# A change to a kernel

A Trainium2 kernel in raw Bass. Each change is traced through the code before it is run; then its result is given, and at the end why.

## The inputs

From the reference program:

~~~python
D_MODEL = 1024
BATCH = 1
SEQ = 1024
DEPTH = 1
CTX_LEN = 256
GRID_W = 64
ROPE_THETA = 10000.0
NORM_EPS = 1e-6
Q_BLOCK = 128
A_HEADS = 4
A_HEAD_DIM = 64
A_WIDTH = A_HEADS * 2 * A_HEAD_DIM
B_HEADS = 8
B_NOPE = 64
B_ROPE = 32
B_VDIM = 64
B_Q_RANK = 256
B_KV_RANK = 128
B_WIDTH = B_HEADS * B_VDIM
MIX_WIDTH = A_WIDTH + B_WIDTH
IN_WIDTH = 3 * A_WIDTH + B_Q_RANK + B_KV_RANK + B_ROPE
SPLIT_POINTS = (A_WIDTH, 2 * A_WIDTH, 3 * A_WIDTH, 3 * A_WIDTH + B_Q_RANK,
                3 * A_WIDTH + B_Q_RANK + B_KV_RANK)
FFN_HIDDEN = -(-8 * D_MODEL // (3 * 256)) * 256
HEAD_DIM = 128
DN_HEADS = D_MODEL // 256
DN_WIDTH = DN_HEADS * HEAD_DIM
CONV_WIDTH = 4
CHUNK = 64
SWA_GROUPS = ((128, 1), (512, 4), (2048, 16))
N_GROUPS = 3
SWA_HEADS = D_MODEL // 256
SWA_WIDTH = SWA_HEADS * HEAD_DIM
ROPE_DIM = HEAD_DIM // 4
ROPE_THETA_2 = 500000.0
N_BRANCHES = 2
EPS = 1e-6
NEG_INF = -1e30
IN_COLS = sum(IN_SIZES)
_drawn_inputs = setup_inputs
def setup_inputs(seed=0):
    out = dict(first_inputs(seed))
    for name, value in second_inputs(seed + 1).items():
        if name != "x":
            out[name + "_2"] = value
    return out
def setup_inputs(seed=0):
    import zlib
    import numpy as np
    out = dict(_drawn_inputs(seed))
    spreads = {}
    factors = {'b_ada': 4.157,
     'q_a_norm': 8.0,
     'kv_a_norm': 8.0,
     'w_q_up': 2.717,
     'diff_lambda': 4.982,
     'diff_subln': 5.815,
     'norm_w_2': 5.251,
     'dn_dt_bias_2': 8.0,
     'dn_norm_w_2': 8.0,
     'q_norm_w_2': 8.0,
     'k_norm_w_2': 8.0}
    for name, (base, spread) in spreads.items():
        noise = np.random.default_rng([zlib.crc32(name.encode()), seed]).standard_normal(out[name].shape)
        drawn = base * np.exp(spread * noise) if base else spread * noise
        out[name] = __import__('jax').numpy.asarray(drawn.astype(out[name].dtype))
    for name, factor in factors.items():
        out[name] = (out[name] * factor).astype(out[name].dtype)
    return out
~~~

## The kernel

This version passes the check below. Parts that the changes do not touch are left out, as marked.

~~~python
import math
from contextlib import ExitStack
import numpy as np
import concourse.bass as bass
from concourse import mybir
F32 = mybir.dt.float32
F32R = mybir.dt.float32r
ALU = mybir.AluOpType
ACT = mybir.ActivationFunctionType
AX_X = mybir.AxisListType.X
ds = bass.ds
P = 128
D = 1024
KT = D // P
LAT, CTX = 1024, 256
TOK = LAT + CTX
NQ = LAT // P
NKEY = TOK // P
BANK = 512
EPS = 1e-6
A_HEADS, B_HEADS = 4, 8
# ... lines 22 to 26 left out
SCALE_A = 64.0 ** -0.5
SCALE_B = 96.0 ** -0.5
# ... lines 29 to 32 left out
LEVELS = 7
# ... lines 34 to 64 left out
    for lv in range(1, LEVELS):
# ... lines 66 to 108 left out
def build(nc, t):
    ctx = ExitStack()
    sem = lambda name: ctx.enter_context(nc.semaphore(name))
# ... lines 112 to 146 left out
    k_a = at("k_a", A0 + 4096, A_HEADS, TOK)
# ... lines 148 to 159 left out
    qs = at("qs", A0 + 27392, 2, LAT)
    st_a = at("st_a", A0 + 29440, 32)
    st_m = at("st_m", A0 + 29472, 2, 2)
# ... lines 163 to 165 left out
    st_x = at("st_x", A0 + 29640, 2, 2)
# ... lines 167 to 206 left out
    rs_d = at("rs_d", A0 + 14336, 2, LAT)
# ... lines 208 to 250 left out
    ps = ctx.enter_context(nc.psum_tensor("ps", [P, 8 * BANK], F32))
    bank = lambda b, n=BANK: ps[:, b * BANK:b * BANK + n]
# ... lines 253 to 261 left out
    dve_step, act_step = sem("dve_step"), sem("act_step")
# ... lines 263 to 288 left out
    dve_did, dve_link, dve_enter, dve_leave = chain(nc.vector, dve_step)
    act_did, act_link, act_enter, act_leave = chain(nc.scalar, act_step)
    norm_squared, norm_summed, norm_rooted, norm_scaled, norm_rounded, norm_finished = (
        sem(f"norm_{n}") for n in ("squared", "summed", "rooted", "scaled", "rounded", "finished"))
    norm_pieces = [0, 0]
    def norm(x, nk, pieces, u, rs, gain, shift, hi, lo, out=None):
        before, before_split = norm_pieces
        norm_pieces[0] += len(pieces)
        norm_pieces[1] += 0 if out is not None else len(pieces)
        def view(a, o, n):
            return a[:, :, o:o + n] if nk > 1 else a[:, o:o + n].rearrange("p (k n) -> p k n", k=1)
        def norm_act(act):
            for p, (o, n, which) in enumerate(pieces):
                if p:
                    act.wait_ge(norm_finished, before + p)
                nc.scalar.activation(u[:, 0:nk, 0:n], view(x, o, n), ACT.Square)\
                    .then_inc(norm_squared, 1)
                act.wait_ge(norm_summed, before + p + 1)
                act_link(nc.scalar.activation(rs[:, 0:n], bank(0, n), ACT.Ln, bias=eps_col[:, 0:1], scale=1.0 / nk))
# ... lines 308 to 315 stand in the diff
                if p:
                    pe.wait_ge(norm_rooted, before + p)
                for k in range(nk):
                    last = nc.tensor.matmul(bank(0, n), ones_mean, u[:, k, 0:n], start=k == 0, stop=k == nk - 1)
                last.then_inc(norm_summed, 1)
# ... lines 321 to 342 stand in the diff
    norm1_act, norm1_pe, norm1_dve, norm1_before = norm(xt5, KT, latp + [(1024, 256, 1)], n_u, n_rs, lambda k, w: ada_1[:, 8 + k, w:w + 1],
                 lambda k, w: ada[:, k, w:w + 1], h_hi, h_lo)
    norm_cq_act, norm_cq_pe, norm_cq_dve, norm_cq_before = norm(cq, 2, latp, nb_u, nb_rs, lambda k, w: pcol[:, ROW_AT["q_a_norm"] + k:ROW_AT["q_a_norm"] + k + 1],
                   None, cq_hi, cq_lo)
    norm_kv_act, norm_kv_pe, norm_kv_dve, norm_kv_before = norm(ckv, 1, latp + [(1024, 256, 0)], nb_u, nb_rs,
                   lambda k, w: pcol[:, ROW_AT["kv_a_norm"]:ROW_AT["kv_a_norm"] + 1], None, ckv_hi, ckv_lo)
# ... lines 349 to 354 left out
    def gemm(pe, m, s, hi, lo, pieces, first=None):
        pe.wait_ge(w_split[s], m + 1)
        for k in range(KT):
            for n_pass, (w, a) in enumerate(((w_hi, hi), (w_hi, lo), (w_lo, hi))):
                for b, o, n in pieces:
# ... lines 360 to 367 left out
    q_staged, scores_ready, maxed, e_ready = sem("q_staged"), sem("scores_ready"), sem("maxed"), sem("e_ready")
# ... lines 369 to 389 left out
    S = lambda *names: [sem(n) for n in names]
# ... lines 391 to 400 left out
    A_TILES = A_HEADS * NQ
    y_mm, y_masked, z_mm, tt_new, t_new, uw_kept, ws_mm, v_new_ready = (
        scores_ready, maxed, e_ready, mixed, turned, pt_act, o_mm, o_kept)
# ... lines 404 to 424 left out
    def _(sp):
# ... lines 426 to 440 left out
        sp.dma_start(lam_in[:, :, :, :].rearrange("p a b n -> p (a b n)"),
                     t["diff_lambda"].rearrange("l a n -> l (a n)").broadcast_to([P, 256])).then_inc(small_in, 16)
        sp.dma_start(alog[:, :], t["dn_a_log_2"].broadcast_to([P, 4])).then_inc(small_in, 16)
        sp.dma_start(dtb[:, :], t["dn_dt_bias_2"].broadcast_to([P, 4])).then_inc(small_in, 16)
# ... lines 445 to 507 left out
        sp.wait_ge(norm_finished, norm_f_before + 2)
# ... lines 509 to 538 left out
    def _(pool):
# ... lines 540 to 544 left out
        def split_chunk(m, s, raw, hi, lo, loaded, used, rounded, split):
# ... lines 546 to 551 left out
            nc.gpsimd.tensor_tensor(flat(lo), flat(raw), flat(hi).bitcast(F32), ALU.subtract)\
# ... lines 553 to 570 left out
    def _(act):
# ... lines 572 to 574 left out
        nc.scalar.activation(pcol[:, 0:N_ROWS], bank(6, N_ROWS), ACT.Copy)
        nc.scalar.activation(pcol[:, CONV_AT:CONV_AT + 48], bank(7, 48), ACT.Copy).then_inc(pcol_ready, 1)
# ... lines 577 to 579 left out
        with act.Fori(0, 5) as i:
            for s in range(2):
                act.wait_ge(x_turned[s], i + 1)
                nc.scalar.activation(xt5[:, 0:4, ds(i * 256 + s * P, P)],
                                     bank(2 * s).rearrange("p (k n) -> p k n", k=4), ACT.Copy).then_inc(xt_act[s], 1)
# ... lines 585 to 588 left out
        for m, keys, n0 in ((M_Q, False, 0), (M_K, True, 2)):
            with act.Fori(0, 2) as i:
                for s in range(2):
                    act.wait_ge(w_done[s], i + m + 1)
                    act.wait_ge(rope_done[s], i + n0 + FREE)
                    if keys:
                        nc.scalar.activation(k_a[:, ds(i * 2 + s, 1), LAT:TOK], bank(3 * s + 2, CTX).rearrange("p (k n) -> p k n", k=1), ACT.Copy)
                    nc.scalar.activation(rope_tmp[:, s, :], bank(3 * s, LAT), ACT.Copy).then_inc(tmp_full[s], 1)
        meet(act, "proj_q")
        with act.Fori(0, 2) as i:
            for s in range(2):
                act.wait_ge(w_done[s], i + M_V + 1)
                nc.scalar.activation(v_tmp[:, s, :], bank(3 * s, TOK), ACT.Copy).then_inc(v_full[s], 1)
        meet(act, "proj_v")
        for s in range(2):
            act.wait_ge(w_done[s], M_C + 1)
            nc.scalar.activation(cq[:, s, :], bank(3 * s, LAT), ACT.Copy).then_inc(c_kept, 1)
        for s, dst in enumerate((ckv[:, :], kr[0:BD, :])):
            act.wait_ge(w_done[s], M_C + 2)
            nc.scalar.activation(dst, ps[0:BD if s else P, 3 * s * BANK:3 * s * BANK + TOK], ACT.Copy)
# ... lines 609 to 611 left out
            nc.scalar.activation(sq_junk[:, qt % 2, :], att[:, qt, ds(h * P, P)], ACT.Square, accum_out=st_a[:, ds(h * NQ + qt, 1)])
        with act.Fori(0, A_HEADS) as h:
            def take_transposes(qt):
                act.wait_ge(turned, h * NQ + qt + 1)
                nc.scalar.activation(pt[:, :], ps[:, 5 * BANK:5 * BANK + TOK], ACT.Copy).then_inc(pt_act, 1)
            for qt in range(NQ):
                if qt:
                    take_transposes(qt - 1)
                act.wait_ge(maxed, h * NQ + qt + 1)
                for w in range(2):
                    last = nc.scalar.activation(e_a[:, qt % 2, w, :], ps[:, w * TOK:(w + 1) * TOK], ACT.Exp,
                                                bias=st_m[:, qt % 2, w:w + 1], scale=SCALE_A,
                                                accum_out=st_s[:, qt % 2, w:w + 1])
                last.then_inc(e_ready, 1)
                if qt >= 2:
                    square_output(h, qt - 2)
            take_transposes(NQ - 1)
            for qt in range(NQ - 2, NQ):
# ... lines 630 to 633 left out
        act.wait_ge(norm_finished, norm_cq_before + 2)
        norm_kv_act(act)
        act.wait_ge(norm_finished, norm_kv_before + 3)
        nc.scalar.activation(qup_hi[:, :, :], qup_raw[:, :, :], ACT.Copy)
        nc.scalar.activation(kvup_hi[:, :], kvup_raw[:, :], ACT.Copy).then_inc(up_hi, 1)
        meet(act, "prep_b")
        for g in range(2):
            for h in range(4):
# ... lines 642 to 645 left out
                nc.scalar.activation(tmp_b[0:BD, h % 2, :], ps[0:BD, 0:LAT], ACT.Copy).then_inc(qb_tmp, 1)
                act.wait_ge(kb_mm, n + 1)
                nc.scalar.activation(k_b[0:NOPE, h, :], ps[0:NOPE, 4 * BANK:4 * BANK + TOK], ACT.Copy).then_inc(kb_kept, 1)
            meet(act, f"heads_b{g}")
            with act.Fori(0, 4) as h:
                act.wait_ge(b_kept, h * NQ + g * 32 + FREE)
                nc.scalar.activation(qs_b[0:BD, :], q_b[0:BD, ds(h, 1), :].rearrange("p k n -> p (k n)"), ACT.Copy)\
                    .then_inc(qb_staged, 1)
                def take_transposes(qt):
                    for j, (k0, k1, t0) in enumerate(((1024, 1280, (2 + 3 * (qt % 2)) * BANK + 256),
                                                      (0, 512, 6 * BANK), (512, 1024, 7 * BANK))):
                        act.wait_ge(b_turned, h * 24 + g * 96 + qt * 3 + j + 1)
                        nc.scalar.activation(pt_b[:, k0:k1], ps[:, t0:t0 + k1 - k0], ACT.Copy).then_inc((b_pt2, b_pt0, b_pt1)[j], 1)
                for qt in range(NQ):
# ... lines 660 to 664 left out
                    nc.scalar.activation(e_b[:, qt % 2, :], bank(b, TOK), ACT.Exp, bias=st_b[:, qt % 2, 0:1],
                                         scale=SCALE_B, accum_out=st_b[:, qt % 2, 1:2]).then_inc(b_e, 1)
                take_transposes(NQ - 1)
            meet(act, f"attn_b{g}")
        act_link(nc.scalar.activation(st_a[:, :], st_a[:, :], ACT.Ln, bias=eps_col[:, 0:1], scale=1.0 / P))
        nc.scalar.activation(st_a[:, :], st_a[:, :], ACT.Exp, scale=-0.5).then_inc(cat_scaled, 1)
        for f in range(KT):
            s = f % 2
            act.wait_ge(cat_taken[s], f // 2 + 1)
            nc.scalar.activation(cat_hi[:, f, :], cat_t[:, s, :], ACT.Copy).then_inc(cat_rounded[s], 1)
# ... lines 675 to 678 left out
        def gate_and_round(i):
# ... lines 680 to 683 left out
            for s in range(2):
                act.wait_ge(wd_done[1], i)
                act.wait_ge(up_mixed[s], i + 1)
                nc.scalar.activation(hid_hi[:, s, :], hid[:, s, :], ACT.Copy).then_inc(hid_rounded[s], 1)
# ... lines 688 to 692 left out
        act.wait_ge(norm_finished, norm_f_before + 2)
# ... lines 694 to 696 left out
        with act.Fori(0, 6) as i:
            for s in range(2):
                act.wait_ge(w_done[s], i + M_DN + 1)
                act.wait_ge(conv_done[s], i + CAT_PAIRS)
                nc.scalar.activation(conv_in[:, s, PAD:PAD + LAT], bank(2 * s, LAT), ACT.Copy).then_inc(conv_full[s], 1)
# ... lines 702 to 706 left out
            for s in range(2):
                act.wait_ge(w_done[s], i + M_DN + 7)
                nc.scalar.activation(dn[:, ds(i * 2 + s, 1), :].rearrange("p k n -> p (k n)"), bank(2 * s, LAT), ACT.Silu)\
                    .then_inc(z_kept[s], 1)
        act.wait_ge(ba_in, 16)
# ... lines 712 to 727 stand in the diff
        act.wait_ge(g_abs, 1)
        nc.scalar.activation(g_e[:, :, :], g_e[:, :, :], ACT.Exp, scale=-1.0).then_inc(gb_exp, 1)
        act.wait_ge(g_one, 1)
        nc.scalar.activation(g_e[:, :, :], g_e[:, :, :], ACT.Ln).then_inc(gb_exp, 1)
        meet(act, "dn_l2")
        flat = lambda a: a[:, :, :].rearrange("p h n -> p (h n)")
        def root_output(c):
# ... lines 735 to 737 left out
            act_link(last)
            act_link(nc.scalar.activation(o_ss[:, :], o_ss[:, :], ACT.Ln, bias=eps_col[:, 0:1], scale=1.0 / P))
            nc.scalar.activation(o_ss[:, :], o_ss[:, :], ACT.Exp, scale=-0.5).then_inc(od_rooted, 1)
        def delta_chunk(c, first):
            act.wait_ge(kv_turned, c + FREE)
            act.wait_ge(ops_ready, c + FREE)
            nc.scalar.activation(st_qkv[:, :, :], qkv[:, :, ds(c * P, P)], ACT.Copy).then_inc(staged, 1)
# ... lines 745 to 752 left out
            nc.scalar.activation(flat(tm), bank(7), ACT.Copy).then_inc(t_kept, 1)
            act.wait_ge(uw_mm, c + 1)
            nc.scalar.activation(flat(u_s), bank(3), ACT.Copy)
            nc.scalar.activation(flat(w_t), bank(4), ACT.Copy).then_inc(uw_kept, 1)
        delta_chunk(0, True)
        with act.Fori(1, NQ) as c:
            act_enter(c - 1, 2)
            delta_chunk(c, False)
            act_leave(2, NQ - 1)
        root_output(NQ)
        meet(act, "delta")
        with act.Fori(0, DN) as h:
            act_enter(h, 6)
            def root(j):
                act.wait_ge(qk_mm, h * 6 + j + 1 + B_HEADS)
                act.wait_ge(qk_done, h * 6 + j + B_HEADS)
                act_link(nc.scalar.activation(rs_s[:, :], bank(4, LAT), ACT.Ln, bias=eps_col[:, 0:1]))
                nc.scalar.activation(rs_s[:, :], rs_s[:, :], ACT.Exp, scale=-0.5).then_inc(qk_rooted, 1)
            act.wait_ge(so_kept, h * NQ + B_TILES + FREE)
            for c in range(10):
                s = c % 2
                act.wait_ge(w_done[s], h * 5 + M_SWA + c // 2 + 1)
                if c < 6:
# ... lines 776 to 778 left out
                    nc.scalar.activation(tmp_s[:, s, :], bank(2 * s, LAT), ACT.Copy, scale=pcol[:, norm_w:norm_w + 1])
                    nc.scalar.activation(sq_s[:, s, :], bank(2 * s, LAT), ACT.Square).then_inc(qk_in, 1)
                elif c < 9:
# ... lines 782 to 785 left out
                    nc.scalar.activation(tmp_s[:, s, :], bank(2 * s, LAT), ACT.Copy).then_inc(vs_in, 1)
# ... lines 787 to 791 left out
            for n in range(NQ):
# ... lines 793 to 797 left out
                for b in range(1, BATCHES[n], 2):
                    act.wait_ge(s_turned, h * ALL_BATCHES + sum(BATCHES[:n]) + b + 1 + B_TILES)
                    w = min(BANK, width - b * BANK)
                    nc.scalar.activation(pt_s[:, 1, 0:w], bank(5, w), ACT.Copy).then_inc(pt_odd, 1)
# ... lines 802 to 809 left out
        nc.scalar.activation(dn_hi[:, :, :], dn[:, :, :], ACT.Copy).then_inc(split_hi, 1)
        nc.scalar.activation(sw_hi[:, :, :], sw[:, :, :], ACT.Copy).then_inc(split_hi, 1)
        meet(act, "split2")
        with act.Fori(0, 4) as i:
            for s in range(2):
                act.wait_ge(merged[s], i + 1 + FFN_PAIRS)
                nc.scalar.activation(m_hi[:, ds(i * 2 + s, 1), :].rearrange("p k n -> p (k n)"), m_t[:, s, :], ACT.Copy)\
# ... lines 817 to 819 left out
        with act.Fori(0, 4) as i:
            for s in range(2):
                act.wait_ge(y_turned[s], i + 1 + DOWNS)
                act.wait_ge(y_stored[s], i * 16 + FREE)
                nc.scalar.activation(y_t[:, s, :, :].rearrange("p q n -> p (q n)"), bank(4 + 2 * s, LAT), ACT.Copy)\
# ... lines 825 to 830 left out
    def _(dve):
        nc.vector.memset(eps_col[:, :], EPS)
        dve.wait_ge(small_in, 48)
        dve_link(nc.vector.tensor_tensor(lam_prod[:, :, :], lam_in[:, :, 0, :], lam_in[:, :, 1, :], ALU.mult))
        nc.vector.tensor_reduce(lam_e[:, :], lam_prod[:, :, :], AX_X, ALU.add).then_inc(lam_summed, 1)
# ... lines 836 to 842 left out
        def add_ada_bias(m0, m1, products):
            dve_link(nc.vector.tensor_tensor(ada[:, m0:m1, :], products.rearrange("p (m w) -> p m w", w=2),
                                             pcol[:, m0:m1].rearrange("p (m w) -> p m w", w=1).broadcast_to([P, m1 - m0, 2]),
                                             ALU.add))
            nc.vector.tensor_scalar(ada_1[:, m0:m1, :], ada[:, m0:m1, :], 1.0, None, ALU.add)
# ... lines 848 to 853 left out
        for m, dst, n0 in ((M_Q, q_a, 0), (M_K, k_a, 2)):
            with dve.Fori(0, 2) as i:
                dve_enter(i, 4)
                for s in range(2):
                    out = dst[:, ds(i * 2 + s, 1), 0:LAT].rearrange("p k n -> p (k n)")
                    dve.wait_ge(tmp_full[s], i + n0 + 1)
                    dve_link(nc.vector.tensor_tensor(out, rope_tmp[:, s, :], cos_a[:, :], ALU.mult))
                    dve.wait_ge(rot_done[s], i + n0 + 1)
                    dve_link(nc.vector.tensor_tensor(rope_tmp[:, s, :], bank(3 * s, LAT), sin_a[:, :], ALU.mult))
                    nc.vector.tensor_tensor(out, out, rope_tmp[:, s, :], ALU.add).then_inc(rope_done[s], 1)
                dve_leave(4, 2)
        meet(dve, "proj_q")
        with dve.Fori(0, 2) as i:
            for s in range(2):
                dve.wait_ge(v_turned[s], i + 1)
                nc.vector.tensor_copy(v_a[:, :, ds(i * 256 + s * P, P)],
                                      bank(3 * s, TOK).rearrange("p (t n) -> p t n", n=P)).then_inc(v_kept[s], 1)
        meet(dve, "proj_v")
        dve.wait_ge(lam_exp, 1)
        nc.vector.scalar_tensor_tensor(minus_lam[:, :], lam_e[:, 1:2], -LAM_INIT, lam_e[:, 0:1], ALU.add, ALU.subtract)
        meet(dve, "proj_c")
# ... lines 875 to 881 stand in the diff
                last = nc.vector.tensor_copy(qs[a:b, w, :], q_a[a:b, ds(h, 1), :].rearrange("p k n -> p (k n)"))
            last.then_inc(q_staged, 1)
            def take_output(qt):
                dve.wait_ge(o_mm, h * NQ + qt + 1 + FREE)
                nc.vector.tensor_scalar(att[:, qt, ds(h * P, P)], ps[:, 7 * BANK + 256:7 * BANK + 384], st_r[:, qt % 2, 0:1],
# ... lines 887 to 894 stand in the diff
                dve_link(nc.vector.tensor_scalar(st_c[:, s, :], st_r[:, s, 1:2], st_s[:, s, 0:1], minus_lam[:, 0:1], ALU.mult, ALU.mult))
                nc.vector.scalar_tensor_tensor(prob[:, s, :], e_a[:, s, 1, :], st_c[:, s, :], e_a[:, s, 0, :],
                                               ALU.mult, ALU.add).then_inc(mixed, 1)
# ... lines 898 to 904 stand in the diff
        norm_cq_dve(dve)
        norm_kv_dve(dve)
        dve.wait_ge(up_hi, 1)
        nc.vector.tensor_tensor(qup_lo[:, :, :], qup_raw[:, :, :], qup_hi[:, :, :].bitcast(F32), ALU.subtract)
        nc.vector.tensor_tensor(kvup_lo[:, :], kvup_raw[:, :], kvup_hi[:, :].bitcast(F32), ALU.subtract).then_inc(up_split, 1)
        dve.wait_ge(kr_rot, 1)
        r = slice(NOPE, BD)
        dve_did(nc.vector.tensor_tensor(tmp_b[r, 0, :], ps[r, 4 * BANK:6 * BANK], sin_b[r, :], ALU.mult))
        dve_link(nc.vector.tensor_tensor(kr[r, 0:LAT], kr[r, 0:LAT], cos_b[r, :], ALU.mult))
        dve_link(nc.vector.tensor_tensor(kr[r, 0:LAT], kr[r, 0:LAT], tmp_b[r, 0, :], ALU.add))
# ... lines 915 to 918 left out
        for g in range(2):
            for h in range(4):
# ... lines 921 to 923 left out
                dve_link(nc.vector.tensor_tensor(q_b[0:BD, h, :], tmp_b[0:BD, h % 2, :], cos_b[0:BD, :], ALU.mult))
                dve.wait_ge(qb_rot, n + 1)
                dve_link(nc.vector.tensor_tensor(tmp_b[0:BD, h % 2, :], ps[0:BD, 2 * BANK:4 * BANK], sin_b[0:BD, :], ALU.mult))
                nc.vector.tensor_tensor(q_b[0:BD, h, :], q_b[0:BD, h, :], tmp_b[0:BD, h % 2, :], ALU.add).then_inc(qb_done, 1)
            meet(dve, f"heads_b{g}")
            with dve.Fori(0, 4) as h:
                dve_enter(h, 2 * NQ)
                def take_output(qt):
                    s = qt % 2
                    dve.wait_ge(b_e, h * NQ + g * 32 + qt + 1 + FREE)
                    dve_link(nc.vector.reciprocal(st_b[:, s, 3:4], st_b[:, s, 1:2]))
                    dve.wait_ge(b_av, h * NQ + g * 32 + qt + 1)
                    t0 = (2 + 3 * s) * BANK
                    nc.vector.tensor_scalar(att[:, qt, ds(h * 64 + 512 + g * 256, 64)], ps[:, t0:t0 + 64], st_b[:, s, 3:4], None, ALU.mult)\
                        .then_inc(b_kept, 1)
                for qt in range(NQ):
                    s, n = qt % 2, h * NQ + g * 32 + qt
                    dve.wait_ge(b_scores, n + 1)
                    dve_link(nc.vector.tensor_reduce(st_b[:, s, 2:3], bank(3 * s, TOK), AX_X, ALU.max))
# ... lines 943 to 946 left out
                dve_leave(2 * NQ, 4)
            meet(dve, f"attn_b{g}")
        dve.wait_ge(cat_scaled, 1)
        for qt in range(NQ):
            a = att[:, qt, 0:512].rearrange("p (h n) -> p h n", h=A_HEADS)
            last = nc.vector.tensor_tensor(a, a, st_a[:, :].rearrange("p (h q w) -> p h q w", q=NQ, w=1)[:, :, qt, :]
                                           .broadcast_to([P, A_HEADS, P]), ALU.mult)
        last.then_inc(att_ready, 1)
        for f in range(KT):
# ... lines 956 to 962 left out
            nc.vector.tensor_tensor(cat_lo[:, f, :], cat_t[:, s, :], cat_hi[:, f, :].bitcast(F32), ALU.subtract)
# ... lines 964 to 974 left out
        def add_down(i):
            for f in range(KT):
# ... lines 977 to 981 left out
                nc.vector.scalar_tensor_tensor(xt[:, f, :], bank(4 + 2 * s, LAT), ada[:, 40 + f, 0:1], xt[:, f, :],
                                               ALU.mult, ALU.add).then_inc(down_added[s], 1)
# ... lines 984 to 999 left out
        dve.wait_ge(norm_finished, norm_f_before + 2)
# ... lines 1001 to 1021 left out
        nc.vector.tensor_tensor(w_ba_lo[:, :, :], w_ba[:, :, :], w_ba_hi[:, :, :].bitcast(F32), ALU.subtract).then_inc(ba_split, 1)
# ... lines 1023 to 1025 left out
        for f0, scale in ((0, SCALE_S), (2, 1.0)):
            with dve.Fori(0, 2) as i:
                for s in range(2):
                    dve.wait_ge(d_rooted[s], i + f0 + 1 + V_PAIRS + FREE)
                    x = qkv[:, ds(i * 2 + 2 * f0 + s, 1), :].rearrange("p k n -> p (k n)")
                    nc.vector.scalar_tensor_tensor(x, x, scale, rs_d[:, s, :], ALU.mult, ALU.mult).then_inc(d_scaled[s], 1)
        per_head = lambda a: a[:, :].rearrange("p (c n) -> p c n", c=1).broadcast_to([P, 8, 4])
        dve.wait_ge(ba_kept, 1)
        dve_link(nc.vector.tensor_tensor(g_x[:, :, :], gb[:, :, 4:8], per_head(dtb), ALU.add))
        nc.vector.scalar_tensor_tensor(g_e[:, :, :], g_x[:, :, :], -1.0, g_x[:, :, :], ALU.mult, ALU.max).then_inc(g_abs, 1)
        dve.wait_ge(gb_exp, 1)
        nc.vector.tensor_scalar(g_e[:, :, :], g_e[:, :, :], 1.0, None, ALU.add).then_inc(g_one, 1)
        dve_link(nc.vector.tensor_scalar(beta[:, :, :], beta[:, :, :], 1.0, None, ALU.add))
        nc.vector.reciprocal(beta[:, :, :], beta[:, :, :])
        dve.wait_ge(gb_exp, 2)
        dve_link(nc.vector.scalar_tensor_tensor(g_x[:, :, :], g_x[:, :, :], 0.0, g_e[:, :, :], ALU.max, ALU.add))
# ... lines 1042 to 1045 left out
        over_heads = lambda m: m.rearrange("p (h n) -> p h n", h=1).broadcast_to([P, DN, P])
        over_cols = lambda a: a.rearrange("p (h n) -> p h n", n=1).broadcast_to([P, DN, P])
# ... lines 1048 to 1057 left out
        def delta_chunk(c, first):
# ... lines 1059 to 1062 left out
            dve_link(nc.vector.tensor_copy(g_c[:, :], bank(2, 4)))
            dve_did(tt_(tail[:, :], in_heads(0)[:, :, P - 1], g_c[:, :], ALU.subtract))
            dve_link(tt_(gx[:, :, :], over_cols(g_c[:, :]), in_heads(0), ALU.subtract))
# ... lines 1066 to 1069 left out
            dve_link(tt_(dc[:, :, :], dc[:, :, :], over_heads(tri), ALU.mult))
            dve_did(tt_(beta_eg[:, :], g_st[:, 4:8], e_gc[:, :], ALU.mult))
            dve_link(tt_(flat(db), bank(1), flat(dc), ALU.mult))
            dve.wait_ge(kk_mm, c + 1)
            dve_link(tt_(flat(u_t), bank(3), flat(db), ALU.mult))
            dve_link(tt_(ym[:, :, :], u_t[:, :, :], over_heads(level[0]), ALU.mult))
            tt_(tt[:, :, :], over_heads(ident), ym[:, :, :], ALU.subtract).then_inc(tt_first, 1)
# ... lines 1077 to 1081 left out
            tt_(ktail[:, :, :], in_heads(5), over_cols(tail[:, :]), ALU.mult)
            tt_(vbeta[:, :, :], in_heads(6), over_cols(g_st[:, 4:8]), ALU.mult)
            tt_(qg[:, :, :], st_qkv[:, 0:4, :], eg[:, :, :], ALU.mult).then_inc(ops_ready, 1)
            tt_(s_dec[:, :, :], state[:, :, :], over_cols(eg[:, :, P - 1]), ALU.mult)
            for lv in range(1, LEVELS):
                n = c * 2 * (LEVELS - 1) + 2 * (lv - 1)
# ... lines 1088 to 1094 stand in the diff
                    dve.wait_ge(z_mm, n + g + 1 + A_TILES + FREE)
                    if lv < LEVELS - 1:
                        tt_(two_heads(tm, g), two_heads(tm, g), product(3 * g + 2, g), ALU.subtract).then_inc(t_new, 1)
                    tt_(two_heads(tt, g), two_heads(tt, g), product(3 * g + 1, g), ALU.subtract).then_inc(tt_new, 1)
            dve.wait_ge(uw_kept, c + 1 + A_TILES)
            dve.wait_ge(ws_mm, c + 1 + A_TILES + FREE)
            tt_(flat(v_new), flat(u_s), bank(5), ALU.subtract).then_inc(v_new_ready, 1)
            dve.wait_ge(state_mm, c + 1)
            tt_(flat(state), flat(s_dec), bank(7), ALU.add).then_inc(state_new, 1)
        delta_chunk(0, True)
        with dve.Fori(1, NQ) as c:
            dve_enter(c - 1, 8)
            delta_chunk(c, False)
            dve_leave(8, NQ - 1)
# ... lines 1109 to 1112 left out
        with dve.Fori(0, DN) as h:
            dve_enter(h, 6 * 3 + NQ * 3)
            def rotate(j):
                dst, s = (q_s if j < 3 else k_s)[:, j % 3, :], j % 2
                dve.wait_ge(qk_mm, h * 6 + j + 1 + B_HEADS)
                dve_link(nc.vector.tensor_tensor(dst, tmp_s[:, s, :], cos_s[:, :], ALU.mult))
                dve_link(nc.vector.tensor_tensor(sq_s[:, s, :], bank(6, LAT), sin_s[:, :], ALU.mult))
                dve_link(nc.vector.tensor_tensor(dst, dst, sq_s[:, s, :], ALU.add))
                dve.wait_ge(qk_rooted, h * 6 + j + 1 + B_HEADS)
                nc.vector.tensor_tensor(dst, dst, rs_s[:, :], ALU.mult).then_inc(qk_done, 1)
# ... lines 1123 to 1127 left out
            def take_output(n):
                s, m = n % 2, h * NQ + n
                dve.wait_ge(s_exp, m + 1 + B_TILES + FREE)
                dve_link(nc.vector.reciprocal(st_w[:, s, 6:7], st_w[:, s, 5:6]))
# ... lines 1132 to 1137 left out
            for n in range(NQ):
# ... lines 1139 to 1142 left out
                for g in range(3):
                    w = min(n + 1, SPAN[g]) * P
                    m0 = STRIP[g] + SPAN[g] * P - w
                    last = nc.vector.tensor_tensor_reduce(
                        out=s_m[:, s, col:col + w], in0=ps[:, col:col + w], in1=mask[:, m0:m0 + w], scale=SCALE_S,
                        scalar=-3.0e38, op0=ALU.add, op1=ALU.max, accum_out=st_w[:, s, g:g + 1])
                    col += w
                dve_link(last)
                dve_link(nc.vector.tensor_reduce(st_w[:, s, 3:4], st_w[:, s, 0:3], AX_X, ALU.max))
# ... lines 1152 to 1162 left out
        for k, (lo, src, hi) in enumerate(((dn_lo, dn, dn_hi), (sw_lo, sw, sw_hi))):
# ... lines 1164 to 1167 left out
        with dve.Fori(0, 4) as i:
            dve_enter(i, 4)
            for s in range(2):
# ... lines 1171 to 1174 left out
                nc.vector.tensor_tensor(m_t[:, s, :], m_t[:, s, :], row(gates, f + 8), ALU.add).then_inc(merged[s], 1)
# ... lines 1176 to 1179 left out
        with dve.Fori(0, 4) as i:
            for s in range(2):
# ... lines 1182 to 1184 left out
                nc.vector.tensor_tensor(y_f[:, s, :], bank(2 * s, LAT), x_piece[:, s, :], ALU.add).then_inc(y_added[s], 1)
    @block.tensor
    def _(pe):
        def turn(dst, src, n=P):
            return nc.tensor.transpose(dst, src, ident[0:n, 0:n])
# ... lines 1190 to 1193 left out
        def turn_x(i):
            for s in range(2):
# ... lines 1196 to 1198 left out
                for k in range(KT):
                    last = turn(ps[:, 2 * s * BANK + k * P:2 * s * BANK + (k + 1) * P], x_tile[:, s, k * P:(k + 1) * P])
# ... lines 1201 to 1205 left out
        with pe.Fori(0, 2) as i:
            for s in range(2):
                pe.wait_ge(ada_in[s], i * 16 + 16)
                for m in range(4):
                    for k in range(KT):
                        last = nc.tensor.matmul(ps[:, ds(i * 16 + 6 * BANK + s * 8 + m * 2, 2)], ada_w[:, s, k, m * P:(m + 1) * P],
# ... lines 1212 to 1218 left out
        for m, pieces, n0 in ((M_Q, two, 0), (M_K, three, 2)):
            with pe.Fori(0, 2) as i:
                for s in range(2):
                    pe.wait_ge(rope_done[s], i + n0 + FREE)
                    gemm(pe, i + m, s, h_hi, h_lo, pieces(3 * s))
# ... lines 1224 to 1229 left out
        with pe.Fori(0, 2) as i:
# ... lines 1231 to 1233 left out
            for s in range(2):
                pe.wait_ge(v_full[s], i + 1)
                for kt in range(NKEY):
                    last = turn(ps[:, 3 * s * BANK + kt * P:3 * s * BANK + (kt + 1) * P], v_tmp[:, s, kt * P:(kt + 1) * P])
# ... lines 1238 to 1240 left out
            gemm(pe, M_C, s, h_hi, h_lo, two(3 * s))
        pe.wait_ge(c_kept, 2)
        for s in range(2):
            gemm(pe, M_C + 1, s, h_hi, h_lo, three(3 * s))
        meet(pe, "proj_c")
# ... lines 1246 to 1260 stand in the diff
                pe.wait_ge(o_kept, n + FREE)
                for kt in range(NKEY):
                    last = turn(ps[:, 5 * BANK + kt * P:5 * BANK + (kt + 1) * P], prob[:, qt % 2, kt * P:(kt + 1) * P])
                last.then_inc(turned, 1)
                pe.wait_ge(pt_act, n + 1)
                pe.wait_ge(ada_in[qt % 2], h * 64 + (qt // 2 + 3) * 16)
                for k in range(KT):
                    last = nc.tensor.matmul(ps[:, ds(h * 16 + 7 * BANK + 384 + qt * 2, 2)], ada_w2[:, qt % 2, k, :],
                                            silu_c[:, k, :], start=k == 0, stop=k == KT - 1)
                last.then_inc(ada_used[qt % 2], 1)
                for kt in range(NKEY):
                    last = nc.tensor.matmul(ps[:, 7 * BANK + 256:7 * BANK + 384], pt[:, kt * P:(kt + 1) * P],
# ... lines 1273 to 1284 left out
        for b in range(2):
            last = nc.tensor.matmul(ps[0:BD, (4 + b) * BANK:(5 + b) * BANK], rot_b[0:BD, 0:BD], kr[0:BD, b * BANK:(b + 1) * BANK],
# ... lines 1287 to 1289 left out
        pe.wait_ge(norm_finished, norm_kv_before + 3)
# ... lines 1291 to 1298 left out
        for g in range(2):
            for h in range(4):
# ... lines 1301 to 1303 left out
                for k in range(2):
                    for n_pass, (w, a) in enumerate(((qup_hi, cq_hi), (qup_hi, cq_lo), (qup_lo, cq_hi))):
                        for b in range(2):
                            last = nc.tensor.matmul(ps[0:BD, b * BANK:(b + 1) * BANK], w[:, k, n * BD:(n + 1) * BD],
# ... lines 1308 to 1320 left out
                for b in range(2):
                    last = nc.tensor.matmul(ps[0:BD, (2 + b) * BANK:(3 + b) * BANK], rot_b[0:BD, 0:BD],
# ... lines 1323 to 1408 left out
        pe.wait_ge(norm_finished, norm3_before + 2)
# ... lines 1410 to 1419 left out
        for qt in range(NQ):
            for k in range(KT):
                for n_pass, (w, a) in enumerate(((w_ba_hi, h2_hi), (w_ba_hi, h2_lo), (w_ba_lo, h2_hi))):
                    last = nc.tensor.matmul(ps[:, 7 * BANK + qt * 8:7 * BANK + qt * 8 + 8], a[:, k, qt * P:(qt + 1) * P],
# ... lines 1424 to 1434 left out
        def per_head(b, lhs, rhs, which=range(DN)):
            for h in which:
# ... lines 1437 to 1446 left out
        def delta_chunk(c, first):
            pe.wait_ge(g_staged, c + 1)
            per_head(0, lambda h: g_st[:, h:h + 1].broadcast_to([P, P]), lambda h: tri)
            per_head(1, lambda h: g_st[:, 4 + h:5 + h].broadcast_to([P, P]), lambda h: ident)
# ... lines 1451 to 1466 left out
            pe.wait_ge(t_kept, c + 1)
            pe.wait_ge(ops_ready, c + 1 + FREE)
            for lv in range(1, LEVELS):
                for g in range(2):
                    if lv > 1:
                        pe.wait_ge(t_new, c * 2 * (LEVELS - 2) + 2 * (lv - 2) + g + 1 + A_TILES)
                    per_head(3 * g, of(u_t), of(tm), pairs[g]).then_inc(y_mm, 1)
                for g in range(2):
                    pe.wait_ge(y_masked, c * 2 * (LEVELS - 1) + 2 * (lv - 1) + g + 1 + A_TILES)
                    last = per_head(3 * g + 1, of(ym), of(tt), pairs[g])
                    if lv < LEVELS - 1:
                        last = per_head(3 * g + 2, of(tt), of(ym), pairs[g])
                    last.then_inc(z_mm, 1)
            pe.wait_ge(tt_new, c * 2 * (LEVELS - 1) + 2 * (LEVELS - 1) + A_TILES)
            per_head(3, of(tt), of(vbeta))
            per_head(4, of(kbg), of(tt)).then_inc(uw_mm, 1)
            pe.wait_ge(uw_kept, c + 1 + A_TILES)
            pe.wait_ge(state_new, c + FREE)
            per_head(5, of(w_t), of(state)).then_inc(ws_mm, 1)
            pe.wait_ge(v_new_ready, c + 1 + A_TILES + FREE)
# ... lines 1487 to 1496 left out
        with pe.Fori(0, DN) as h:
            def after(c):
# ... lines 1499 to 1507 left out
                elif c < 9:
# ... lines 1509 to 1511 left out
                    for q in range(NQ):
                        last = turn(ps[:, 4 * BANK + q * P:4 * BANK + (q + 1) * P], tmp_s[:, s, q * P:(q + 1) * P])
# ... lines 1514 to 1523 left out
            def scores(n):
                pe.wait_ge(s_masked, h * NQ + n + B_TILES)
                for g, kt, col in window_tiles(n):
                    last = nc.tensor.matmul(ps[:, col:col + P], q_s[:, g, n * P:(n + 1) * P], k_s[:, g, kt * P:(kt + 1) * P],
                                            start=True, stop=True)
                last.then_inc(s_mm, 1)
            def attend(n):
# ... lines 1531 to 1533 left out
                def turn_batch(b):
                    for j in range(4 * b, min(4 * b + 4, len(tiles))):
                        last = turn(ps[:, (4 + b % 2) * BANK + (j % 4) * P:(4 + b % 2) * BANK + (j % 4 + 1) * P],
# ... lines 1537 to 1571 left out
        with pe.Fori(0, 4) as i:
            for s in range(2):
                pe.wait_ge(w_split[s], i + M_BRANCH + 1)
                pe.wait_ge(merged[s], i + FFN_PAIRS)
                for k in range(KT):
                    hi, lo = (dn_hi, dn_lo) if k < 4 else (sw_hi, sw_lo)
# ... lines 1578 to 1608 left out
~~~

## The check

Each version is built for the chip and then run in the instruction-level simulator with its race detector on. The run must end, and the outputs must be finite and agree with the reference within bounds. A version can fail by a data race, a semaphore race, a deadlock, NaN or inf, wrong values, a read of memory that it has not written, or a refusal by the build. The simulator fills memory that was never written with NaN and refuses most reads of bytes that still belong to an earlier tile. The race detector takes semaphore waits and drains, with what follows from them, as order. Queue order serves between TensorE's matmuls and transposes, except in the row-tile case below; on another engine it does not order a compute instruction's write after an earlier compute instruction's read, whatever the distance. It also counts as data races, when nothing orders them, two engines on one PSUM bank and 32-partition quadrant, reads included; two matmuls from different row tiles of one tiling mode into one bank and quadrant; and two Pool instructions in which different Q7 cores both read or both write the same 16 partitions, the cores being counted from each operand's start partition. A wait on an engine's compute instruction covers its earlier compute instructions. Most reads of SBUF or PSUM bytes last written under another tensor's name are refused, padding included.

## Change 1, to the kernel above

~~~diff
--- before.py
+++ after.py
@@ -308,8 +308,12 @@
                 nc.scalar.activation(rs[:, 0:n], rs[:, 0:n], ACT.Exp, scale=-0.5).then_inc(norm_rooted, 1)
                 if out is None:
                     act.wait_ge(norm_scaled, before_split + p + 1)
-                    nc.scalar.activation(view(hi, o, n), u[:, 0:nk, 0:n], ACT.Copy)\
-                        .then_inc(norm_rounded, 1)
+                    if shift is None:
+                        last = nc.scalar.activation(view(hi, o, n), u[:, 0:nk, 0:n], ACT.Copy)
+                    else:
+                        for k in range(nk):
+                            last = nc.scalar.activation(hi[:, k, o:o + n], u[:, k, 0:n], ACT.Identity, bias=shift(k, which))
+                    last.then_inc(norm_rounded, 1)
         def norm_pe(pe):
             for p, (o, n, which) in enumerate(pieces):
                 pe.wait_ge(norm_squared, before + p + 1)
@@ -321,22 +325,22 @@
         def norm_dve(dve):
             for p, (o, n, which) in enumerate(pieces):
                 dve.wait_ge(norm_rooted, before + p + 1)
-                rs_k = rs[:, 0:n].rearrange("p (k n) -> p k n", k=1).broadcast_to([P, nk, n])
-                dve_link(nc.vector.tensor_tensor(u[:, 0:nk, 0:n], view(x, o, n), rs_k, ALU.mult))
                 for k in range(nk):
                     dst = u[:, k, 0:n] if out is None else out[:, k, o:o + n]
-                    if shift is None:
-                        last = nc.vector.tensor_scalar(dst, u[:, k, 0:n], gain(k, which), None, ALU.mult)
-                    else:
-                        last = nc.vector.tensor_scalar(dst, u[:, k, 0:n], gain(k, which),
-                                                       shift(k, which), ALU.mult, ALU.add)
+                    last = nc.vector.scalar_tensor_tensor(dst, view(x, o, n)[:, k, :], gain(k, which), rs[:, 0:n],
+                                                          ALU.mult, ALU.mult)
                 if out is not None:
                     last.then_inc(norm_finished, 1)
                     continue
                 last.then_inc(norm_scaled, 1)
                 dve.wait_ge(norm_rounded, before_split + p + 1)
-                nc.vector.tensor_tensor(view(lo, o, n), u[:, 0:nk, 0:n],
-                                        view(hi, o, n).bitcast(F32), ALU.subtract).then_inc(norm_finished, 1)
+                if shift is None:
+                    last = nc.vector.tensor_tensor(view(lo, o, n), u[:, 0:nk, 0:n], view(hi, o, n).bitcast(F32), ALU.subtract)
+                else:
+                    for k in range(nk):
+                        last = nc.vector.scalar_tensor_tensor(lo[:, k, o:o + n], u[:, k, 0:n], shift(k, which),
+                                                              hi[:, k, o:o + n].bitcast(F32), ALU.add, ALU.subtract)
+                last.then_inc(norm_finished, 1)
         return norm_act, norm_pe, norm_dve, before
     eps_col = at("eps_col", 8600, 1)
     latp = [(0, 512, 0), (512, 512, 0)]
@@ -712,16 +716,18 @@
         nc.scalar.activation(w_ba_hi[:, :, :], w_ba[:, :, :], ACT.Copy).then_inc(ba_hi, 1)
         meet(act, "dn_proj")
         with act.Fori(0, 4) as i:
-            act_enter(i, 2)
+            act_enter(i, 1)
             for s in range(2):
                 act.wait_ge(d_scaled[s], i + ROPES)
                 nc.scalar.activation(sq_d[:, s, :], qkv[:, ds(i * 2 + s, 1), :].rearrange("p k n -> p (k n)"), ACT.Square)\
                     .then_inc(d_squared[s], 1)
             for s in range(2):
                 act.wait_ge(d_summed[s], i + 1 + V_PAIRS)
-                act_link(nc.scalar.activation(rs_d[:, s, :], bank(2 * s, LAT), ACT.Ln, bias=eps_col[:, 0:1], scale=float(P)))
+            both = rs_d[:, :, :].rearrange("p s n -> p (s n)")
+            act_link(nc.scalar.activation(both, bank(0, 2 * LAT), ACT.Ln, bias=eps_col[:, 0:1], scale=float(P)))
+            for s in range(2):
                 nc.scalar.activation(rs_d[:, s, :], rs_d[:, s, :], ACT.Exp, scale=-0.5).then_inc(d_rooted[s], 1)
-            act_leave(2, 4)
+            act_leave(1, 4)
         act.wait_ge(ba_kept, 1)
         nc.scalar.activation(beta[:, :, :], gb[:, :, 0:4], ACT.Exp, scale=-1.0)
         nc.scalar.activation(ealog[:, :], alog[:, :], ACT.Exp)
@@ -875,7 +881,7 @@
         nc.vector.memset(qs[64:128, 0, :], 0.0)
         nc.vector.memset(qs[0:64, 1, :], 0.0)
         with dve.Fori(0, A_HEADS) as h:
-            dve_enter(h, 3 * NQ)
+            dve_enter(h, 4 * NQ)
             dve.wait_ge(o_mm, h * NQ + FREE)
             for w in range(2):
                 a, b = 64 * w, 64 * w + 64
@@ -887,8 +893,9 @@
                                         None, ALU.mult).then_inc(o_kept, 1)
             for qt in range(NQ):
                 s, n = qt % 2, h * NQ + qt
-                dve.wait_ge(scores_ready, n + 1)
-                dve_link(nc.vector.tensor_reduce(st_x[:, s, :], ps[:, 0:2 * TOK].rearrange("p (w n) -> p w n", w=2), AX_X, ALU.max))
+                for w in range(2):
+                    dve.wait_ge(scores_ready, h * 2 * NQ + 2 * qt + w + 1)
+                    dve_link(nc.vector.tensor_reduce(st_x[:, s, w:w + 1], ps[:, w * TOK:(w + 1) * TOK], AX_X, ALU.max))
                 nc.vector.tensor_scalar(st_m[:, s, :], st_x[:, s, :], -SCALE_A, None, ALU.mult).then_inc(maxed, 1)
                 dve.wait_ge(e_ready, n + 1 + FREE)
                 dve_link(nc.vector.reciprocal(st_r[:, s, :], st_s[:, s, :]))
@@ -898,7 +905,7 @@
                 if qt:
                     take_output(qt - 1)
             take_output(NQ - 1)
-            dve_leave(3 * NQ, A_HEADS)
+            dve_leave(4 * NQ, A_HEADS)
         meet(dve, "attn_a")
         add_ada_bias(16, 48, ps[:, 7 * BANK + 384:7 * BANK + 448])
         dve.wait_ge(up_in, 64)
@@ -1088,7 +1095,7 @@
                 two_heads = lambda a, g: a[:, 2 * g:2 * g + 2, :]
                 product = lambda b, g: bank(b)[:, 2 * g * P:(2 * g + 2) * P].rearrange("p (h n) -> p h n", h=2)
                 for g in range(2):
-                    dve.wait_ge(y_mm, n + g + 1 + A_TILES)
+                    dve.wait_ge(y_mm, n + g + 1 + 2 * A_TILES)
                     tt_(two_heads(ym, g), product(3 * g, g), level[lv].rearrange("p (h n) -> p h n", h=1).broadcast_to([P, 2, P]),
                         ALU.mult).then_inc(y_masked, 1)
                 for g in range(2):
@@ -1246,15 +1253,11 @@
         with pe.Fori(0, A_HEADS) as h:
             def scores(qt):
                 pe.wait_ge(e_ready, h * NQ + qt + FREE)
-                for w in range(2):
-                    o = 0
-                    while o < TOK:
-                        c = w * TOK + o
-                        n = min(TOK - o, BANK - c % BANK)
-                        last = nc.tensor.matmul(ps[:, c:c + n], qs[:, w, qt * P:(qt + 1) * P], k_a[:, ds(h, 1), o:o + n],
-                                                start=True, stop=True)
-                        o += n
-                last.then_inc(scores_ready, 1)
+                for pieces in (((0, 0, 512), (0, 512, 512), (0, 1024, 256), (1, 0, 256)), ((1, 256, 512), (1, 768, 512))):
+                    for w, o, n in pieces:
+                        last = nc.tensor.matmul(ps[:, w * TOK + o:w * TOK + o + n], qs[:, w, qt * P:(qt + 1) * P],
+                                                k_a[:, ds(h, 1), o:o + n], start=True, stop=True)
+                    last.then_inc(scores_ready, 1)
             def attend(qt):
                 n = h * NQ + qt
                 pe.wait_ge(mixed, n + 1)
~~~

### Trace

**1. The hunks.**
- a. `norm_act`: with a shift, `hi` is written per k by `ACT.Identity` with `bias=shift(k, which)`. Touches `u`, `hi`, `norm_rounded`.
- b. `norm_dve`: one `scalar_tensor_tensor` per k replaces the multiply and the `tensor_scalar`, one `dve_link` goes, and `lo` is formed per k with the shift. Touches `x`, `u`, `rs`, `lo`, `out`, `norm_scaled`, `norm_finished`.
- c. ScalarE l2 loop: one `Ln` over `bank(0, 2 * LAT)` into all of `rs_d`; `act_enter`/`act_leave` count 2 to 1.
- d. `dve_enter(h, 4 * NQ)`.
- e. Two max reduces per qt, each behind its own `scores_ready` wait.
- f. `dve_leave(4 * NQ, A_HEADS)`.
- g. The `y_mm` offset becomes `2 * A_TILES`.
- h. `scores`: two groups of matmuls, two increments of `scores_ready`.

**2. Hunk h, columns.** With TOK = 1280 the output columns are `w * TOK + o`. Group one writes 0–511 (bank 0), 512–1023 (bank 1), 1024–1279 (bank 2, low half) and 1280–1535 (bank 2, high half). Group two writes 1536–2047 (bank 3) and 2048–2559 (bank 4). The old loop cut the same six pieces: for w=1, c=1280 gives n = 512 − 256 = 256, then 512 and 512. Each output lies inside one bank, and keys 0–1279 are covered for both w.

**3. Hunk e, counts.** Each `scores(qt)` adds 2, so 16 per head. The wait is `h * 2 * NQ + 2 * qt + w + 1`: h=0, qt=0 waits for 1 and 2; h=1, qt=3 for 23 and 24; h=3, qt=7 for 63 and 64. These are exactly the two increments of that tile. Could a later increment meet the wait instead? All come from matmuls, and the Trainium skill's page "TensorE: Matmul & The Clock Gate" states that matmuls complete in program order, so value v names one instruction.

**4. Does the early reduce share a bank with group two?** The w=0 reduce reads `ps[:, 0:1280]`, banks 0 to 2, after the first increment. That increment sits on piece `(1, 0, 256)`, the last write into bank 2. What may still run is group two in banks 3 and 4, which the reduce does not touch. The w=1 reduce reads 1280–2559, banks 2 to 4, after the second increment, when all six matmuls are finished. The placement of `(1, 0, 256)` in group one closes the suspicion.

**5. Reduces against ScalarE and the next scores.** ScalarE's `Exp` reads both halves after `act.wait_ge(maxed, h * NQ + qt + 1)`. `maxed` is raised by the `tensor_scalar` on `st_m`, which follows the `dve_link` on the second reduce, and that wait covers the first. The reduces of qt+1 wait on `scores_ready`, raised by matmuls behind `pe.wait_ge(e_ready, h * NQ + qt + FREE)`, unchanged, and `e_ready` is raised by the last `Exp` of qt. So VectorE and ScalarE never meet on banks 0–4. The `st_x[:, s, w:w + 1]` writes fill both entries of slot s; the earlier read of that slot, at qt−2, is covered by the later links on the same engine.

**6. Link counts on VectorE.** Per qt: two reduces, `reciprocal`, `st_c`, so 4; `take_output` has no link. 4 × 8 = 32 per head, which matches `4 * NQ` in both `dve_enter` and `dve_leave`. The body of `chain` is left out. The link removed in hunk b lies outside any printed `Fori`, in code that calls `dve_link` without a hand-written count.

**7. Hunk g.** `y_mm` is `scores_ready`, which now ends attention at 4 × 16 = 64 = `2 * A_TILES`. In `delta_chunk` TensorE raises `y_mm` twice per level, 12 per chunk. With n = 12c + 2(lv − 1), c=0, lv=1 waits for 65 and 66; c=3, lv=4 for 107 and 108; c=7, lv=6 for 159 and 160 = 64 + 96. The other aliases, such as `maxed`, `e_ready` and `mixed`, still rise 32 times in attention and keep `A_TILES`. No other wait on `y_mm` or `scores_ready` appears in the printed lines.

**8. Hunk c.** Both waits `d_summed[s], i + 1 + V_PAIRS` now precede the single `Ln`. It reads columns 0–2047, banks 0–3, the union of the old `bank(0, LAT)` and `bank(2, LAT)`. `rs_d` is shaped (2, 1024), so s=0 takes banks 0–1 and s=1 banks 2–3. The page "ScalarE: Activation LUTs" gives a largest PSUM free size of 4K, and 2048 fits. Is `rs_d` overwritten while VectorE still reads trip i−1? Both `act.wait_ge(d_scaled[s], i + ROPES)` come earlier in the trip, and `d_scaled[s]` is raised by the instruction that reads `rs_d[:, s, :]`; that wait also follows from `d_rooted`, covering ScalarE's previous `Exp`. The `act_link` orders both `Exp` after the `Ln`, and one link per trip matches `act_enter(i, 1)` and `act_leave(1, 4)`. Each `d_rooted[s]` is raised after the whole `Ln`, so a wait on it covers the read of all four banks. TensorE's side of this loop is left out.

**9. Hunks a and b, values.** `u = (x · gain) · rs` equals the old product up to rounding. Then `hi` = rounded(`u` + shift) and `lo = (u + shift) − hi`, so hi + lo = u + shift as before. With `shift is None` the old copy and subtract remain. When `out is not None` the shift is no longer applied anywhere. The printed calls (`norm1`, `norm_cq`, `norm_kv`) pass no `out`; the call behind `norm_f_before` is left out.

**10. Hunks a and b, order.** VectorE writes `u[:, k, 0:n]` after `norm_rooted`, which follows `norm_summed`, the last matmul reading `u`, and `norm_squared`. The per-k writes are disjoint and read only `x`, `rs` and the gain, so the removed link has nothing left to order. ScalarE reads `u` after `norm_scaled`, raised by the last k and covering the rest. VectorE reads `hi` and its own `u` after `norm_rounded`, which follows from `norm_scaled`. The next `Square` waits `norm_finished, before + p`. With no `out`, each semaphore still rises once per piece.

**11. New read of `ada` by ScalarE.** `shift` is `ada[:, k, w:w + 1]`, written by VectorE in `add_ada_bias`. ScalarE reads it only after `norm_scaled`, raised by a later VectorE instruction, and a wait covers that engine's earlier instructions. The call for rows 0–15 is left out; the old `tensor_scalar` read the same rows in `norm1_dve`, and `ada_1`, still read there as gain, is derived from them.

**12. Legality.** The bias is a `[128, 1]` SBUF pointer, which the ScalarE page cited in step 8 allows, and identity sits in every table set. The new VectorE instructions have all operands in SBUF starting at partition 0. For nk=1, `view(x, o, n)[:, k, :]` indexes the k=1 rearrangement and gives `[128, n]`. The per-k shift branch indexes three-dimensional `hi` and `lo`, and the printed nk=1 call has no shift. No allocation changes.

**13. Weighing.** No fault follows from the printed lines. The riskiest new access is the w=0 reduce over bank 2 while TensorE continues, closed by `(1, 0, 256)` standing in the first group before `last.then_inc(scores_ready, 1)`. Residual doubt lies in omitted lines: a norm call with both `out` and a shift, and the body of `chain`. The version is expected to pass.

Verdict before the run: it passes the check (chance of passing: 82 in 100).

### Result

The version passed the check.

## Why change 1 passed

A near version failed with a data race:

~~~text
PsumBankConflict: PSUM bank conflict (core 0): DVE READ(ps) and the earlier Activation READ(ps) both use PSUM bank 2, partitions 0-31, and nothing orders them: the earlier instruction is Activation instruction #68 and engine DVE is only synchronized with Activation instructions through #67.
Prior Instruction I-1009 : ACT Activation wait:S[maxed]>=R[Activation_tmp_1006] out=[dt.float32@e_a_87_set:[[5120, 128], [1, 1280]], dt.float32@st_s_93_set:[[4, 128], [1, 1]]] in=[dt.float32@ps_set:[[4096, 128], [1, 1280]], dt.float32@st_m_92_set:[[4, 128], [1, 1]], 0.125, 0] func=ActivationFunctionType.Exp 
[cut]
~~~

From that version to this one:

~~~diff
--- before.py
+++ after.py
@@ -622,6 +622,6 @@
                 if qt:
                     take_transposes(qt - 1)
+                act.wait_ge(maxed, h * NQ + qt + 1)
                 for w in range(2):
-                    act.wait_ge(maxed, h * 2 * NQ + 2 * qt + w + 1)
                     last = nc.scalar.activation(e_a[:, qt % 2, w, :], ps[:, w * TOK:(w + 1) * TOK], ACT.Exp,
                                                 bias=st_m[:, qt % 2, w:w + 1], scale=SCALE_A,
@@ -897,5 +897,5 @@
                     dve.wait_ge(scores_ready, h * 2 * NQ + 2 * qt + w + 1)
                     dve_link(nc.vector.tensor_reduce(st_x[:, s, w:w + 1], ps[:, w * TOK:(w + 1) * TOK], AX_X, ALU.max))
-                    nc.vector.tensor_scalar(st_m[:, s, w:w + 1], st_x[:, s, w:w + 1], -SCALE_A, None, ALU.mult).then_inc(maxed, 1)
+                nc.vector.tensor_scalar(st_m[:, s, :], st_x[:, s, :], -SCALE_A, None, ALU.mult).then_inc(maxed, 1)
                 dve.wait_ge(e_ready, n + 1 + FREE)
                 dve_link(nc.vector.reciprocal(st_r[:, s, :], st_s[:, s, :]))
@@ -1476,5 +1476,5 @@
                     per_head(3 * g, of(u_t), of(tm), pairs[g]).then_inc(y_mm, 1)
                 for g in range(2):
-                    pe.wait_ge(y_masked, c * 2 * (LEVELS - 1) + 2 * (lv - 1) + g + 1 + 2 * A_TILES)
+                    pe.wait_ge(y_masked, c * 2 * (LEVELS - 1) + 2 * (lv - 1) + g + 1 + A_TILES)
                     last = per_head(3 * g + 1, of(ym), of(tt), pairs[g])
                     if lv < LEVELS - 1:
~~~

The weak place is PSUM bank 2. With `TOK` = 1280, half w=0 spans columns 0–1279 (banks 0–2) and half w=1 spans 1280–2559 (banks 2–4), so both share bank 2 (1024–1535). The rule is in the check's description and in the Trainium skill's page "PSUM — Partial Sum Buffer": two engines on one bank and quadrant collide, even two reads of disjoint columns. The message agrees.

Against TensorE, piece `(1, 0, 256)` carries the first `scores_ready` increment, so bank 2 is fully written before the w=0 reduce. Against ScalarE, `maxed` rises once per tile, on the `tensor_scalar` over `st_m[:, s, :]`, after the `dve_link` on the w=1 reduce. `act.wait_ge(maxed, h * NQ + qt + 1)` holds both `Exp` behind it.

The near version raised `maxed` per half and waited for `h * 2 * NQ + 2 * qt + w + 1`. An `Exp` could then start after the first reduce alone. The message names I-1009, an `Exp` of 1280 columns waiting on `maxed`, against a VectorE read of bank 2. That is likely the w=0 `Exp` against the w=1 reduce; the VectorE instruction is cut from the message. The same reduce line stands here, protected by the single later `maxed`. Neither version's chip behaviour is shown: not run.

The trace in hindsight. Steps 4 and 5 decided it: step 4 closed bank 2 against TensorE, and step 5 placed `maxed` after the second reduce's link, the order the near version lost. Step 13 ranked the TensorE side riskiest; the near failure came from ScalarE.

Step 12 is false in "all operands in SBUF": the new per-half `tensor_reduce` reads `ps`, in PSUM, as its single tensor input, which is legal.

Steps 5, 6, 8, 9 and 11 rested on left-out lines: `FREE`, `chain`, `ROPES` and TensorE's l2 side, the `out` call, the first `add_ada_bias` call. The pass settles, in the simulator, the link counts and that no dropped shift moved the outputs out of bounds.

To carry over. When one PSUM producer or reader is split into halves with their own semaphore steps, map each half's columns to banks. Where a boundary falls inside a bank, check that each other engine's access to that bank and quadrant is ordered against both halves' accesses there, reads included.
